# A change to a kernel

A Trainium2 kernel in Tile. Each change is traced through the code before it is run; then its result is given, and at the end why.

## The inputs

From the reference program:

~~~python
D_MODEL = 2048
BATCH = 1
SEQ = 256
DEPTH = 1
CHUNK = 64
Q_BLOCK = 128
EPS = 1e-6
DN_HEADS = 8
DN_DK = 128
DN_DV = 128
CONV_K = 4
FOX_HEADS = 8
FOX_DH = 128
DN_QK = DN_HEADS * DN_DK
DN_V = DN_HEADS * DN_DV
FOX_W = FOX_HEADS * FOX_DH
MIX_WIDTH = DN_V + FOX_W
CONV_CH = 2 * DN_QK + DN_V
IN_SIZES = (DN_QK, DN_QK, DN_V, DN_V, DN_HEADS, DN_HEADS, FOX_W, FOX_W, FOX_W, FOX_HEADS)
IN_WIDTH = 2 * DN_QK + 2 * DN_V + 2 * DN_HEADS + 3 * FOX_W + FOX_HEADS
N_GROUPS = 4
EXPERTS_PER_GROUP = 8
TOP_K = 2
D_EXPERT = 512
kernel_name = 'hybrid_deltanet_fox_hmoe_block'
_drawn_inputs = setup_inputs
def setup_inputs(seed: int = 0) -> dict:
    key = jax.random.key(seed)
    ks = jax.random.split(key, 24)
    f32 = jnp.float32
    L, D = DEPTH, D_MODEL
    nrm = lambda k_, shape, fan: jax.random.normal(k_, shape, f32) * (fan ** -0.5)
    dt = jax.random.uniform(ks[8], (L, DN_HEADS), f32, 0.001, 0.1)
    return {
        'x': jax.random.normal(ks[0], (BATCH, SEQ, D), f32),
        'c': jax.random.normal(ks[1], (BATCH, D), f32),
        'w_ada': nrm(ks[2], (L, D, 6 * D), D),
        'b_ada': 0.01 * jax.random.normal(ks[3], (L, 6 * D), f32),
        'norm1_g': 1.0 + 0.01 * jax.random.normal(ks[4], (L, D), f32),
        'w_in': nrm(ks[5], (L, D, IN_WIDTH), D),
        'conv_w': nrm(ks[6], (L, CONV_K, CONV_CH), CONV_K),
        'a_log': jnp.log(jax.random.uniform(ks[7], (L, DN_HEADS), f32, 1.0, 16.0)),
        'dt_bias': dt + jnp.log(-jnp.expm1(-dt)),
        'dn_onorm_g': 1.0 + 0.01 * jax.random.normal(ks[9], (L, DN_DV), f32),
        'fox_f_bias': jax.random.uniform(ks[10], (L, FOX_HEADS), f32, 1.0, 3.0),
        'w_out': nrm(ks[11], (L, MIX_WIDTH, D), MIX_WIDTH),
        'norm2_g': 1.0 + 0.01 * jax.random.normal(ks[12], (L, D), f32),
        'w_router_group': nrm(ks[13], (L, D, N_GROUPS), D),
        'b_router_group': 0.01 * jax.random.normal(ks[14], (L, N_GROUPS), f32),
        'w_router_expert': nrm(ks[15], (L, D, N_GROUPS * EXPERTS_PER_GROUP), D),
        'b_router_expert': 0.01 * jax.random.normal(ks[16], (L, N_GROUPS * EXPERTS_PER_GROUP), f32),
        'w1': nrm(ks[17], (L, N_GROUPS, EXPERTS_PER_GROUP, D, D_EXPERT), D),
        'w3': nrm(ks[18], (L, N_GROUPS, EXPERTS_PER_GROUP, D, D_EXPERT), D),
        'w2': nrm(ks[19], (L, N_GROUPS, EXPERTS_PER_GROUP, D_EXPERT, D), D_EXPERT),
        'final_g': 1.0 + 0.01 * jax.random.normal(ks[20], (D,), f32),
    }
def setup_inputs(seed=0):
    import zlib
    import numpy as np
    out = dict(_drawn_inputs(seed))
    spreads = {}
    factors = {'norm1_g': 3.947,
     'dn_onorm_g': 2.68,
     'norm2_g': 3.351,
     'b_router_group': 32.671,
     'b_router_expert': 3.198,
     'final_g': 32.804}
    for name, (base, spread) in spreads.items():
        noise = np.random.default_rng([zlib.crc32(name.encode()), seed]).standard_normal(out[name].shape)
        drawn = base * np.exp(spread * noise) if base else spread * noise
        out[name] = __import__('jax').numpy.asarray(drawn.astype(out[name].dtype))
    for name, factor in factors.items():
        out[name] = (out[name] * factor).astype(out[name].dtype)
    return out
~~~

## The kernel

This version passes the check below. Parts that the changes do not touch are left out, as marked.

~~~python
from contextlib import ExitStack
import concourse.bass as bass
import concourse.tile as tile
from concourse import mybir
from concourse._compat import with_exitstack
F32 = mybir.dt.float32
FR = mybir.dt.float32r
BF = mybir.dt.bfloat16
I32 = mybir.dt.int32
AF = mybir.ActivationFunctionType
OP = mybir.AluOpType
AX = mybir.AxisListType
PSUM = bass.MemoryType.PSUM
P = 128
D = 2048
T = 256
NJ = D // P
IN_W = 7192
ADA_W = 6 * D
NE = 32
DE = 512
EPS = 1e-6
BIG = 1.0e30
SLOTS = 64
RB = 9
RC = 8
GA = 1
WB = 5
LW1 = 2
# ... lines 30 to 35 stand in the diff
PN = 0
PD = 0
PH = 0
PC = 0
PF = 0
LP = (1024,)
NF = 2
AHEAD = 2
ADA_GAP = -23.0
C_LOAD = 1.28
C_ADA = 0.86
C_STEP = 2.7
C_HEAD = 0.27
NS = 10
KQ = 4
MAN = ''
MAN1 = 'PS'
YO = 4
YR = 3
C_INIT = 5.0
ORDER = (0, 1, 2, 3, 4, 5, 6)
JORD = (0, 1, 2, 3)
DB = 4
SY = 1
YD = 2
Y2 = 2
CB = 4
# ... lines 63 to 69 stand in the diff
CAP = SLOTS
O_QA, O_KA, O_VA, O_ZA, O_AB, O_QB, O_KB, O_VB, O_F = 0, 1024, 2048, 3072, 4096, 4112, 5136, 6160, 7184
EARLY_COLS = (O_KA, O_QA, O_VA, O_ZA, O_ZA + 512, O_VB, O_VB + 512)
# ... lines 73 to 79 stand in the diff
    f = np.arange(P)[None, :]
    k = np.zeros((P, C_W), np.float32)
    k[:, C_ID:C_ID + P] = p == f
    k[:, C_TRI:C_TRI + P] = f >= p
    k[:, C_STR:C_STR + P] = f > p
    k[:, C_NEG:C_NEG + P] = np.where(f < p, -BIG, 0.0)
    k[:, C_FOX:C_FOX + P] = np.where(f > p, -BIG, 0.0)
    k[:, C_FOX + 2 * P:C_FOX + 3 * P] = np.where(f > p, -BIG, 0.0)
    k[:, C_LEV:C_LEV + P] = p // 16 == f // 16
    for i in range(1, 3):
        b = 8 << i
        k[:, C_LEV + i * P:C_LEV + (i + 1) * P] = (p // (2 * b) == f // (2 * b)) & (p // b % 2 == 0) & (f // b % 2 == 1)
    c = np.arange(32)[None, :]
    k[:, C_STK:C_STK + 32] = p % 32 == c
# ... lines 94 to 97 left out
S_DT, S_AL, S_FB, S_RG, S_RE, S_DN, S_W = 0, 8, 16, 24, 28, 60, 188
@with_exitstack
def block_kernel(ctx: ExitStack, tc: tile.TileContext, x, w_mod, w_gate, w_in, w_ab, w_out, w_router, w1, w3, w2,
                 vecs, rows, small, consts, out, dbg=None):
# ... lines 102 to 106 left out
    cp = ctx.enter_context(tc.tile_pool(name="cp", bufs=1))
    V = cp.tile([P, V_W], F32, name="V")
    SM = cp.tile([P, S_W], F32, name="SM")
    KC = cp.tile([P, C_LATE], F32, name="KC")
    MOD = cp.tile([P, 3, 512], F32, name="MOD")
    nc.sync.dma_start(V, vecs)
    nc.scalar.dma_start(KC, consts[:, 0:C_LATE])
    ident = KC[:, C_ID:C_ID + P]
    strict = KC[:, C_STR:C_STR + P]
    ones = cp.tile([P, P], F32, name="ones")
    nc.vector.memset(ones, 1.0)
# ... lines 118 to 121 left out
    nc.gpsimd.memset(MOD, 0.0)
    hst = ExitStack()
    hpool = hst.enter_context(tc.tile_pool(name="hpool", bufs=1, side="right"))
    wst = ExitStack()
    fst = ExitStack()
    fr = fst.enter_context(tc.tile_pool(name="fr", bufs=1))
    fw = fst.enter_context(tc.tile_pool(name="fw", bufs=1))
    fm = fst.enter_context(tc.tile_pool(name="fm", bufs=1))
    ps_acc = wst.enter_context(tc.tile_pool(name="ps_acc", bufs=4, space=PSUM))
    ps_ada = wst.enter_context(tc.tile_pool(name="ps_ada", bufs=1, space=PSUM))
    front = ExitStack()
    ps_s = front.enter_context(tc.tile_pool(name="ps_s", bufs=3, space=PSUM))
    kp = front.enter_context(tc.tile_pool(name="kp", bufs=1))
    pst1 = ExitStack()
    p1 = pst1.enter_context(tc.tile_pool(name="p1", bufs=1))
    def slot(name, dt=F32):
# ... lines 138 to 152 stand in the diff
    nc.vector.scalar_tensor_tensor(sc_t, sc_t, 1.0, V[:, V_C:V_C + NJ], op0=OP.add, op1=OP.mult)
    nc.vector.tensor_scalar(sc_t, sc_t, 0.5, None, op0=OP.mult)
    cbc = p1.tile([P, NJ, 32], F32, name="cbc")
    nc.vector.tensor_copy(cbc, sc_t[:, :, None].to_broadcast([P, NJ, 32]))
    def rsq(dst, ss, scale, n, e=nhalf):
        nc.gpsimd.tensor_scalar(dst, ss, scale, EPS, op0=OP.mult, op1=OP.add)
        nc.gpsimd.tensor_tensor(dst, dst, e[:, :n], op=OP.pow)
    dummy = fw.tile([P, 1024], F32, name="dummy", tag="wL", bufs=3)
    ssx = cp.tile([P, 2], F32, name="ssx")
    ssp = cp.tile([P, 2, 2], F32, name="ssp")
    for t in range(2):
        for u in range(2):
            nc.scalar.activation(dummy, xq[t][u], AF.Square, accum_out=ssp[:, t, u:u + 1])
    nc.vector.tensor_reduce(ssx, ssp, axis=AX.X, op=OP.add)
    rx = cp.tile([P, 2], F32, name="rx")
    rsq(rx, ssx, 1.0 / D, 2)
    xT = [slot("xT").rearrange("p (j t) -> p j t", j=4) for _ in range(4)]
# ... lines 170 to 172 left out
    def x_transpose(j):
        pt = ps_s.tile([P, T], F32, name="pt", tag="s")
        for t in range(2):
            nc.tensor.transpose(pt[:, t * P:(t + 1) * P], xq[t][j // 8][:, j % 8 * P:(j % 8 + 1) * P], ident)
        nc.scalar.activation(xT[j // 4][:, j % 4], pt, AF.Copy)
    def ada_load(g, n, q):
        wt = p1.tile([P, 4, 512], F32, name="mt", tag="mt", bufs=R1)
        nc.sync.dma_start(wt, w_mod[g, n, q])
        return wt
    M1 = cp.tile([P, 2, NJ], F32, name="M1")
    hH = hpool.tile([P, NJ, T], FR, name="hH")
    hL = hpool.tile([P, NJ, T], FR, name="hL")
    def ada_dve(wt, acc, q):
        for i in range(4):
            j = 4 * q + i
            if j == 0:
                nc.vector.tensor_scalar(acc, wt[:, i], sc_t[:, j:j + 1], None, op0=OP.mult)
            else:
                nc.vector.scalar_tensor_tensor(acc, wt[:, i], sc_t[:, j:j + 1], acc, op0=OP.mult, op1=OP.add)
    def mod_T(n):
        ps = ps_ada.tile([P, 512], F32, name="ada", tag="ada")
        mrow = p1.tile([P, 512], F32, name="mrow", tag="mrow", bufs=2)
        arow = p1.tile([P, 512], F32, name="arow", tag="arow", bufs=2)
        for q in range(4):
            wt = ada_load(0, n, q)
            ada_dve(wt, arow, q)
            yield 1
            wt = ada_load(1, n, q)
            for i in range(4):
                nc.tensor.matmul(ps[32 * i:32 * i + 32], cbc[:, 4 * q + i, :], wt[:, i],
                                 start=q == 0, stop=q == 3, tile_position=(0, 32 * i))
            if q == 3:
                nc.scalar.activation(mrow, ps, AF.Copy)
                rows_1[n] = (mrow, arow)
            yield 1
    rows_1 = {}
    def mod_fin(n):
        src = rows_1[n]
        pt = ps_s.tile([P, 2, 4], F32, name="ptm", tag="s")
        for k, row, sel in ((1, src[0], kc(C_STK, 1)), (0, src[1], ones[:, 0:1])):
            for b in range(4):
                nc.tensor.matmul(pt[:, k, b:b + 1], row[:, b * P:(b + 1) * P], sel, start=True, stop=True)
        d = M1[:, :, 4 * n:4 * n + 4]
        nc.vector.tensor_tensor(d, pt, V[:, V_SH:V_SH + 32].rearrange("p (k j) -> p k j", k=2)[:, :, 4 * n:4 * n + 4],
                                op=OP.add)
        d = d[:, 1]
        nc.vector.scalar_tensor_tensor(d, d, 1.0, V[:, V_N1 + 4 * n:V_N1 + 4 * n + 4], op0=OP.add, op1=OP.mult)
        for j in range(4 * n, 4 * n + 4):
            hf = p1.tile([P, T], F32, name="hf", tag="hf", bufs=3)
            nc.scalar.activation(hf, xT[n][:, j - 4 * n], AF.Identity, scale=M1[:, 1, j:j + 1], bias=M1[:, 0, j:j + 1])
            nc.scalar.activation(hH[:, j], hf, AF.Copy)
            nc.vector.tensor_tensor(hL[:, j], hf, hH[:, j].bitcast(F32), op=OP.subtract)
    clock = [0.0, 0.0]
    mod_col = {2: 0, 4: 1, 3: 2, 5: 2}
    ada_todo = [(g, j) for g in (2, 4, 3, 5) for j in range(NJ)]
    ada_got = []
    ada_ps = []
    def ada_get():
        g, j = ada_todo.pop(0)
        wt = fp.tile([P, D], F32, name="at", tag="at", bufs=ARB)
# ... lines 233 to 249 stand in the diff
            (nc.scalar, nc.gpsimd, nc.sync)[PQ].dma_start(S2, m[0:P:32].rearrange("i (q j) -> i q j", j=NJ))
            (nc.scalar, nc.gpsimd, nc.sync)[PQ].dma_start(m[0:P:32], rows[:, 3])
        done.add(("ada", g))
    def ada_some(k):
        for _ in range(k):
            if ada_todo:
                ada_get()
            if len(ada_got) > ALAG or (ada_got and not ada_todo):
                ada_use()
    urgent, heads, active, lazy = [], [], [], []
    done = set()
    def early_(gen, off):
        while True:
            if off:
                with tc.high_priority(off):
                    r = next(gen, None)
            else:
                r = next(gen, None)
# ... lines 268 to 270 left out
    def pump():
        if urgent and next(urgent[0], None) is None:
            urgent.pop(0)
        while len(active) < NF:
# ... lines 275 to 278 left out
            active.append(ready[0][1])
        for _ in range(min(HP, len(active))):
            g = active.pop(0)
            r = next(g, None)
            if r is not None:
                active.append(g)
                clock[0] += r
        for g in list(lazy):
            if next(g, None) is None:
                lazy.remove(g)
# ... lines 289 to 292 left out
        while not all(k in done for k in keys):
# ... lines 294 to 301 left out
    def w_load():
        src, c0, j0 = w_todo.pop(0)
        raw = fr.tile([P, 2, 512], F32, name="wr", tag="wr", bufs=WB)
        clock[1] += C_LOAD
        nc.sync.dma_start(raw, src[c0, j0 // 2])
        w_raw.append((j0, raw))
    def w_next():
        while len(w_ready) <= AHEAD and (w_raw or w_todo):
# ... lines 310 to 314 left out
            nc.scalar.activation(H, rw, AF.Copy)
# ... lines 316 to 322 left out
            w_ready.append((j0, H, L))
        return w_ready.pop(0)
    def acc_pair(pool, tag):
        return [pool.tile([P, 512], F32, name="acc", tag=tag) for _ in range(2)]
# ... lines 327 to 331 left out
    def step(acc, form, lh, ll, first, last, before=None):
        acc = halves(acc, form)
        for _ in range(2):
            j0, H, L = w_next()
            clock[0] += C_STEP
            if before:
                before(j0)
            for a, (wt, hs) in enumerate(((H, lh), (H, ll), (L, lh))):
                for j in (j0, j0 + 1):
                    ht = hs[j // 4][:, j % 4]
                    st, sp_ = j == first and a == 0, j == last and a == 2
                    if form == "T":
                        for b in range(4):
                            nc.tensor.matmul(acc[b], wt[:, j - j0, b * P:(b + 1) * P], ht,
                                             start=st and b % 2 == 0, stop=sp_, skip_group_check=True)
                    else:
                        for t in range(2):
                            nc.tensor.matmul(acc[t], ht[:, t * P:(t + 1) * P], wt[:, j - j0], start=st, stop=sp_)
                if b_now[0] == 3:
                    ada_n()
                pump()
    def ada_n():
        while ada_todo and clock[1] + ADA_GAP < clock[0]:
# ... lines 355 to 361 stand in the diff
    def proj(form, lh=None, ll=None, before=None):
        acc = acc_pair(ps_acc, "acc")
        for q in range(4):
            step(acc, form, lh or hHb, ll or hLb, 0, NJ - 1, before)
            ada_n()
        if form == "T":
            return acc
        drain_urgent()
        return acc
    wab = p1.tile([P, NJ, 32], F32, name="wab")
    nc.gpsimd.memset(wab, 0.0)
    order = ExitStack()
    ET = mybir.EngineType
    EM = dict(P=ET.PE, D=ET.DVE, A=ET.Activation, G=ET.Pool, S=ET.SP)
    if MAN1:
        order.enter_context(tc.manual_schedule(engines={EM[k] for k in MAN1}))
    acc_k = acc_pair(ps_acc, "acc")
    rot = [acc_pair(ps_acc, "acc"), acc_pair(ps_s, "s")]
    spill = {}
    def spilled(name, c, b, acc):
        form = "T" if c < 3 else "B"
        step(acc, form, hHb, hLb, 4 * b, 4 * b + 3)
        if b == 0:
            spill[name] = slot("spill")
        for u in range(2):
            sl = spill[name][:, u * 512:(u + 1) * 512]
            if b == 0:
                nc.scalar.activation(sl, acc[u], AF.Copy)
# ... lines 390 to 401 stand in the diff
        for c in range(7):
            for _ in range(MP[c]):
                next(m)
            if c == 6:
                mod_fin(b + 1)
            if c == 0:
                step(acc_k, "T", hHb, hLb, 0, NJ - 1)
            else:
# ... lines 410 to 416 stand in the diff
    if ms:
        order2.enter_context(tc.manual_schedule(engines=ms))
    b_now[0] = 3
    gp = ps_s.tile([P, T], F32, name="gp", tag="s")
    for j in range(NJ):
        i = j % 4
        for hi, hp in enumerate((hH, hL)):
            nc.tensor.matmul(gp[32 * i:32 * i + 32], wab[:, j], hp[:, j].bitcast(F32),
                             start=j < 4 and hi == 0, stop=j >= NJ - 4 and hi == 1, tile_position=(0, 32 * i))
    gs = kp.tile([P, T], F32, name="gs")
    nc.scalar.activation(gs, gp, AF.Copy)
    pst1.close()
    fp = front.enter_context(tc.tile_pool(name="fp", bufs=1, reuse_waits="tile"))
# ... lines 430 to 444 left out
    nc.scalar.activation(pick, ident[0:32, 0:8], AF.Copy)
    def row_bcast(ps, hd, c0, n, stop):
        for a, g in enumerate((growH, growL)):
            nc.tensor.matmul(ps, pick[:, hd:hd + 1].to_broadcast([32, P]), g[:, c0:c0 + n], start=a == 0,
                             stop=stop and a == 1, skip_group_check=True)
    s_count = [0]
    def s_tile(shape, name):
        s_count[0] += 1
        if s_count[0] % 4 == 0 and SA:
            return ps_ada.tile(shape, F32, name=name, tag="ada")
        return ps_s.tile(shape, F32, name=name, tag="s")
    def gates():
# ... lines 457 to 464 left out
        for t in range(2):
            nc.vector.tensor_tensor(W[:, t, 0:8], G[:, t, 0:8], SM[:, S_DT:S_DT + 8], op=OP.add)
            nc.vector.tensor_tensor(W[:, t, 8:16], G[:, t, 16:24], SM[:, S_FB:S_FB + 8], op=OP.add)
        nc.vector.tensor_scalar(W[:, :, 8:16], W[:, :, 8:16], -1.0, None, op0=OP.mult)
        nc.vector.tensor_scalar(dnh, SM[:, S_DN:S_DN + P], 0.5, None, op0=OP.mult)
# ... lines 470 to 474 left out
        nc.scalar.activation(al, SM[:, S_AL:S_AL + 8], AF.Exp)
        nc.scalar.activation(eb, G[:, :, 8:16], AF.Exp, scale=-1.0)
        nc.scalar.activation(E1, W, AF.Abs)
        nc.scalar.activation(E1, E1, AF.Exp, scale=-1.0)
# ... lines 479 to 492 left out
        for _ in range(8):
            yield 1
        pg = s_tile([P, 2, 2, 32], "pg")
        for t in range(2):
            nc.tensor.matmul(pg[:, 0, t], triu, gl[:, t], start=True, stop=True)
            nc.tensor.matmul(pg[:, 1, t], ones, gl[:, t], start=True, stop=True)
# ... lines 499 to 501 left out
        pr = s_tile([P, 2, T], "pr")
        for t in range(2):
            nc.tensor.matmul(pr[0:32, 0, t * P:(t + 1) * P], gl[:, t], triu, start=True, stop=True)
        nc.tensor.matmul(pr[0:32, 1, 0:P], lf[:, 0], triu, start=True, stop=True)
        nc.tensor.matmul(pr[0:32, 1, P:], lf[:, 0], ones, start=True, stop=False)
        nc.tensor.matmul(pr[0:32, 1, P:], lf[:, 1], triu, start=False, stop=True)
        for c0, src in ((0, pr[0:32, 0]), (256, pr[0:32, 1, 0:P]), (384, pr[0:32, 1])):
            n = src.shape[-1]
            nc.scalar.activation(growH[:, c0:c0 + n], src, AF.Copy)
            nc.vector.tensor_tensor(growL[:, c0:c0 + n], src, growH[:, c0:c0 + n].bitcast(F32), op=OP.subtract)
        done.add("gates")
        yield 1
    def head_data(name, w, bufs):
        return fp.tile([P, w, T], F32, name=name, tag=name, bufs=bufs)
    def conv_silu(ps, blk, dst):
        acc = dst
        cw = V[:, V_CW:V_CW + 96]
        nc.scalar.activation(acc, ps, AF.Copy, scale=cw[:, 72 + blk:73 + blk])
        for s in range(1, 4):
            tap = (3 - s) * 24 + blk
            nc.vector.scalar_tensor_tensor(acc[:, s:], ps[:, :T - s], cw[:, tap:tap + 1], acc[:, s:],
                                           op0=OP.mult, op1=OP.add)
        th = fp.tile([P, T], F32, name="cth", tag="cth", bufs=CB)
        nc.scalar.activation(th, acc, AF.Tanh, scale=0.5)
        nc.vector.scalar_tensor_tensor(dst, th, 1.0, acc, op0=OP.add, op1=OP.mult)
    live = {"kq": 0, "dec": 0, "vT": 0, "ev": 0}
# ... lines 528 to 536 left out
    def evac(acc, scale=1.0):
# ... lines 538 to 558 left out
    def z_gen(gr):
        for t in range(2):
            g = spill[f"z{gr}"][:, t * 512:(t + 1) * 512].rearrange("p (h d) -> p h d", h=4)
            gz[gr, t] = g
            for u in range(2):
                zs = g[:, 2 * u:2 * u + 2]
                th = fp.tile([P, 2, P], F32, name="zth", tag="cth", bufs=CB)
# ... lines 566 to 570 left out
    def dn_group(gr):
# ... lines 572 to 576 left out
        def norms():
            yield from wait_for("gates", ("kq", gr, 0), ("kq", gr, 1))
            for h in range(4):
                pt = s_tile([P, 2, 2, P], "ptk")
# ... lines 581 to 610 left out
    def dn_pre(gr, br2s):
# ... lines 612 to 655 left out
        for _ in range(YD):
# ... lines 657 to 667 left out
        for i in (1, 0):
            n = 3 - i
            r = 17 * i + 1
            xs = Xd[:, :, 16 * (i + 1):64].rearrange("p q (k c) -> p q c k", c=16)[:, :, i + 1:4]
# ... lines 672 to 688 left out
        for _ in range(Y2):
# ... lines 690 to 692 left out
    def dn_head(gr, hd, vs, sqs, sq2, hx):
# ... lines 694 to 699 left out
        pt = s_tile([P, 2, P], "ptm2")
# ... lines 701 to 703 left out
        nc.scalar.activation(Mt, pt, AF.Copy, scale=-1.0)
# ... lines 705 to 760 left out
        on = fp.tile([P, 2, P], F32, name="on", tag="on", bufs=2)
# ... lines 762 to 767 left out
        for _ in range(YO):
# ... lines 769 to 771 left out
        for _ in range(YO):
# ... lines 773 to 806 left out
        for _ in range(YF):
# ... lines 808 to 840 left out
    for c in ORDER:
        acc = proj("T")
# ... lines 843 to 855 left out
    xp = ctx.enter_context(tc.tile_pool(name="xp", bufs=1, side="right", reuse_waits="tile"))
    X2 = xp.tile([P, 2, D], F32, name="X2")
# ... lines 858 to 861 left out
    cof = xp.tile([P, 2, NE], F32, name="cof")
# ... lines 863 to 867 left out
    acc = proj("B", mixH, mixL, flush)
# ... lines 869 to 872 left out
    hq = ctx.enter_context(tc.tile_pool(name="hq", bufs=1, side="right", reuse_waits="tile"))
    h2p = hq.tile([P, 2, NJ, P], F32, name="h2p")
    ring2 = ctx.enter_context(tc.tile_pool(name="ring2", bufs=RB, side="right", reuse_waits="tile"))
    lst = ExitStack()
    wp = lst.enter_context(tc.tile_pool(name="wp", bufs=1, side="right", reuse_waits="tile"))
    ps_w = lst.enter_context(tc.tile_pool(name="ps_w", bufs=1, space=PSUM, reuse_waits="tile"))
    wqs = ExitStack()
    wq = wqs.enter_context(tc.tile_pool(name="wq", bufs=1, reuse_waits="tile"))
# ... lines 881 to 897 left out
    def mix_out(n, acc, g1b, G2b):
        xg = [wq.tile([P, 512], F32, name="xg", tag="xg", bufs=2) for _ in range(2)]
        for t in range(2):
            xs = X2[:, t, n * 512:(n + 1) * 512]
# ... lines 902 to 908 left out
        for _ in range(OY):
            yield 1
        for k2 in range(2):
            pt = ps_w.tile([P, 2, T], F32, name="ptr", tag="w", bufs=2)
# ... lines 913 to 919 left out
            for a in range(2):
                m = 4 * n + 2 * k2 + a
                nc.tensor.matmul(pre[64 * a:64 * a + 36], WR[:, m], xt[:, a], start=m < 2, stop=m >= NJ - 2,
                                 tile_position=(0, 64 * a))
            yield 1
    for n in range(4):
        g1b = bcast(wq.tile([P, 512], F32, name="g1b", tag="g1b", bufs=2), MOD[:, 0], n)
        G2b = bcast(wq.tile([P, 512], F32, name="G2b", tag="G2b", bufs=2), MOD[:, 1], n)
        if n:
            acc = proj("B", mixH, mixL)
        urgent.append(mix_out(n, acc, g1b, G2b))
        if n == 1:
            pc = ps_w.tile([P, 2, 64], F32, name="pc", tag="w", bufs=2)
            for j in range(NJ):
                nc.tensor.matmul(pc[0:1, 0, 0:36], S2[:, j:j + 1], WP[:, j], start=j == 0, stop=j == NJ - 1)
            cr = wp.tile([1, 36], F32, name="cr")
            nc.scalar.activation(cr, pc[0:1, 0, 0:36], AF.Copy)
            nc.tensor.matmul(pc[:, 1, 0:36], ones[0:1], cr, start=True, stop=True)
            con = wp.tile([P, 36], F32, name="con")
            nc.vector.tensor_tensor(con, pc[:, 1, 0:36], SM[:, S_RG:S_RG + 36], op=OP.add)
    nc.scalar.dma_start(MOD[0:P:32, 1], rows[:, 5])
    while lazy or urgent:
# ... lines 942 to 945 left out
    ring3 = est.enter_context(tc.tile_pool(name="ring3", bufs=RC, reuse_waits="tile"))
    ep = est.enter_context(tc.tile_pool(name="ep", bufs=1, reuse_waits="tile"))
    r2 = xp.tile([P, 2], F32, name="r2")
    nc.vector.tensor_reduce(r2, sp, axis=AX.X, op=OP.add)
    rsq(r2, r2, 1.0 / D, 2)
    R = wp.tile([P, 2, 36], F32, name="R")
    nc.scalar.activation(rs[0:36], pre[0:36], AF.Copy)
# ... lines 953 to 956 left out
    for t in range(2):
        nc.vector.scalar_tensor_tensor(R[:, t], rq[:, t], r2[:, t:t + 1], con, op0=OP.mult, op1=OP.add)
    dump("X2", X2)
    dump("h2p", h2p)
    dump("R", R)
    def col(name, n=1, dt=F32):
        return ep.tile([P, 2, n], dt, name=name)
    def first_max(v, n, name):
        mx = col("mx" + name)
        nc.vector.tensor_reduce(mx, v, axis=AX.X, op=OP.max)
        c = col("c" + name, n)
        nc.vector.tensor_tensor(c, v, mx.to_broadcast([P, 2, n]), op=OP.is_ge)
        nc.vector.scalar_tensor_tensor(c, c, -100.0, KC[:, None, C_IO:C_IO + n].to_broadcast([P, 2, n]),
                                       op0=OP.mult, op1=OP.add)
        mi = col("mi" + name)
        nc.vector.tensor_reduce(mi, c, axis=AX.X, op=OP.min)
        nc.vector.tensor_tensor(c, c, mi.to_broadcast([P, 2, n]), op=OP.is_equal)
# ... lines 974 to 976 left out
    eg = col("eg", 4)
    nc.vector.tensor_tensor(eg, GLv, mxg.to_broadcast([P, 2, 4]), op=OP.subtract)
    nc.scalar.activation(eg, eg, AF.Exp)
    pgr = col("pgr")
    nc.vector.tensor_reduce(pgr, eg, axis=AX.X, op=OP.add)
    el4 = ep.tile([P, 2, 4, 8], F32, name="el4")
    ohb = ohg[:, :, :, None].to_broadcast([P, 2, 4, 8])
    nc.vector.tensor_tensor(el4, R[:, :, 4:36].rearrange("p t (g e) -> p t g e", g=4), ohb, op=OP.mult)
    el = col("el", 8)
    nc.vector.tensor_reduce(el, el4.rearrange("p t g e -> p t e g"), axis=AX.X, op=OP.add)
    mx1, oh1 = first_max(el, 8, "a")
    el2 = col("el2", 8)
    nc.vector.scalar_tensor_tensor(el2, oh1, -BIG, el, op0=OP.mult, op1=OP.add)
    mx2, oh2 = first_max(el2, 8, "b")
    ed = col("ed")
    nc.vector.tensor_tensor(ed, mx2, mx1, op=OP.subtract)
    nc.scalar.activation(ed, ed, AF.Exp)
    sw = col("sw")
# ... lines 995 to 997 left out
    sel8 = col("sel8", 8)
    nc.vector.tensor_tensor(sel8, oh1, oh2, op=OP.add)
    sel = ep.tile([P, 2, 4, 8], F32, name="sel")
    nc.vector.tensor_tensor(sel, ohb, sel8[:, :, None, :].to_broadcast([P, 2, 4, 8]), op=OP.mult)
    pk = ps_w.tile([P, 3, NE], F32, name="pk", tag="w", bufs=2)
    sels = sel.rearrange("p t g e -> p t (g e)")
    nc.tensor.matmul(pk[:, 0], strict, sels[:, 0], start=True, stop=True)
    nc.tensor.matmul(pk[:, 1], ones, sels[:, 0], start=True, stop=False)
    nc.tensor.matmul(pk[:, 1], strict, sels[:, 1], start=False, stop=True)
    nc.tensor.matmul(pk[:, 2], ones, sels[:, 0], start=True, stop=False)
    nc.tensor.matmul(pk[:, 2], ones, sels[:, 1], start=False, stop=True)
    nc.vector.tensor_tensor(oh1, oh1, sw.to_broadcast([P, 2, 8]), op=OP.mult)
    nc.vector.tensor_tensor(oh2, oh2, ed.to_broadcast([P, 2, 8]), op=OP.mult)
    nc.vector.tensor_tensor(oh1, oh1, oh2, op=OP.add)
    nc.vector.tensor_tensor(comb.rearrange("p t (g e) -> p t g e", g=4), ohb,
                            oh1[:, :, None, :].to_broadcast([P, 2, 4, 8]), op=OP.mult)
    okm = col("okm", NE)
    nc.vector.tensor_scalar(okm, pk[:, 0:2], float(CAP), None, op0=OP.is_lt)
    nc.vector.tensor_tensor(cof, comb, okm, op=OP.mult)
    nc.vector.tensor_tensor(cof, comb, cof, op=OP.subtract)
    nc.vector.tensor_tensor(okm, okm, sels, op=OP.mult)
    nc.vector.scalar_tensor_tensor(posm, pk[:, 0:2], 1.0, okm, op0=OP.add, op1=OP.mult)
    nc.vector.tensor_scalar(posm, posm, -1.0, None, op0=OP.add)
    mc = ep.tile([P, 1], F32, name="mc")
    nc.vector.tensor_reduce(mc, pk[:, 2], axis=AX.X, op=OP.max)
    nc.vector.tensor_copy(cnt, mc)
    dump("comb", comb)
    dump("posm", posm)
    lst.close()
    wst.close()
    sf = xp.tile([P, 2, 4], F32, name="sf")
    ps_h = est.enter_context(tc.tile_pool(name="ps_h", bufs=2, space=PSUM, reuse_waits="tile"))
    ps_o = est.enter_context(tc.tile_pool(name="ps_o", bufs=4, space=PSUM, reuse_waits="tile"))
    ps_g = est.enter_context(tc.tile_pool(name="ps_g", bufs=2, space=PSUM, reuse_waits="tile"))
    ring_n = [0]
# ... lines 1033 to 1043 stand in the diff
    w1_r = w1.rearrange("e (p j) f -> e p j f", j=NJ)
    w3_r = w3.rearrange("e (p j) f -> e p j f", j=NJ)
    w2_r = w2.rearrange("e (c p) d -> e p c d", p=P)
# ... lines 1047 to 1101 stand in the diff
        nc.vector.tensor_tensor(oh, iota[:, None, None, :].to_broadcast([P, 2, 2, SLOTS]),
                                posm[:, :, e0:e0 + 2, None].to_broadcast([P, 2, 2, SLOTS]), op=OP.is_equal)
        ohr = ep.tile([P, 2, 2, SLOTS], F32, name="ohr", tag="ohr", bufs=1)
        nc.vector.tensor_tensor(ohr.rearrange("p t a s -> p t (a s)"), oh.rearrange("p t a s -> p t (a s)"),
                                r2[:, :, None].to_broadcast([P, 2, 2 * SLOTS]), op=OP.mult)
        ohw = ep.tile([P, 2, 2, SLOTS], F32, name="ohw", tag="ohw", bufs=2)
        nc.vector.tensor_tensor(ohw, oh, comb[:, :, e0:e0 + 2, None].to_broadcast([P, 2, 2, SLOTS]), op=OP.mult)
        return ohr, ohw
    def gather(ohr, heT, j4):
        pg_ = ps_g.tile([P, 4, P], F32, name="pgt", tag="g")
        for jj in range(4):
            for t in range(2):
                nc.tensor.matmul(pg_[:, jj], h2p[:, t, 4 * j4 + jj], ohr[:, t], start=t == 0, stop=t == 1)
        nc.vector.tensor_tensor(heT[:, 4 * j4:4 * j4 + 4], pg_,
                                S2[:, 4 * j4:4 * j4 + 4, None].to_broadcast([P, 4, P]), op=OP.add)
    def he_tile():
        return ep.tile([P, NJ, P], F32, name="heT", tag="heT", bufs=2)
    def up(pr, heT, first=None):
        e0 = 2 * pr
        h1 = ps_h.tile([P, 512], F32, name="h1", tag="h")
        h3 = ps_h.tile([P, 512], F32, name="h3", tag="h")
        for q in range(4):
            if first and q < 3:
                gather(first, heT, q + 1)
            for hx, wr in ((h1, w1_r), (h3, w3_r)):
                wt = []
                for i in range(2):
                    tl = ring2_tile().rearrange("p (j f) -> p j f", j=4)
                    nc.sync.dma_start(tl, wr[e0 + i, :, 4 * q:4 * q + 4])
                    wt.append(tl)
                for jj in range(4):
                    j = 4 * q + jj
                    for i in range(2):
                        nc.tensor.matmul(hx[64 * i:64 * i + 64], heT[:, j, 64 * i:64 * i + 64], wt[i][:, jj],
                                         start=j == 0, stop=j == NJ - 1, tile_position=(0, 64 * i))
        th = ep.tile([P, 512], F32, name="eth", tag="eth", bufs=1)
        nc.scalar.activation(th, h1, AF.Tanh, scale=0.5)
        nc.vector.scalar_tensor_tensor(th, th, 1.0, h1, op0=OP.add, op1=OP.mult)
        nc.vector.scalar_tensor_tensor(th, th, 0.5, h3, op0=OP.mult, op1=OP.mult)
        return th
    def turn(th, ohw):
        pt = ps_g.tile([P, 4, P], F32, name="pht", tag="g")
        for c in range(4):
            nc.tensor.transpose(pt[:, c], th[:, c * P:(c + 1) * P], ident)
        hT = ep.tile([P, 4, P], F32, name="hidT", tag="hidT", bufs=1)
        nc.scalar.activation(hT, pt, AF.Copy)
        pw = ps_g.tile([P, 2, P], F32, name="pwt", tag="g")
        for t in range(2):
            nc.tensor.transpose(pw[:, t], ohw[:, t].rearrange("p a b -> p (a b)"), ident)
        ow = ep.tile([P, 2, P], F32, name="ow", tag="ow", bufs=1)
# ... lines 1152 to 1158 stand in the diff
    gather(route[0], heT, 0)
    for pr in range(NE // 2):
        e0 = 2 * pr
        last = pr == NE // 2 - 1
        th = up(pr, heT, None if pr else route[0])
        if not last:
            coming = routes(pr + 1)
            heT = he_tile()
            for j4 in range(4):
                gather(coming[0], heT, j4)
        else:
            w2t = [ring2.tile([P, 2048], F32, name="r2t", tag="r2t").rearrange("p (c f) -> p c f", c=4)
                   for _ in range(8)]
            for n in range(4):
                for cs in (slice(0, 2), slice(2, 4)):
                    for i in range(2):
# ... lines 1175 to 1181 stand in the diff
            route = coming
        po = [ps_o.tile([P, 512], F32, name="po", tag="o") for _ in range(4)]
        ob = ep.tile([P, D], F32, name="ob", tag="ob", bufs=1)
        def scatter(t, n):
            py = ps_g.tile([P, 512], F32, name="py", tag="g")
            nc.tensor.matmul(py, ow[:, t], ob[:, n * 512:(n + 1) * 512], start=True, stop=True)
            xs = X2[:, t, n * 512:(n + 1) * 512]
            nc.vector.tensor_tensor(xs, xs, py, op=OP.add)
            return xs
        def scale_out(n):
            nc.vector.tensor_tensor(ob[:, n * 512:(n + 1) * 512], po[n], g2b[n], op=OP.mult)
        if not last:
            for c in range(4):
                wt = []
                for i in range(2):
                    tl = ring2_tile()
                    nc.sync.dma_start(tl, w2_r[e0 + i, :, c])
                    wt.append(tl)
                for n in range(4):
                    for i in range(2):
                        nc.tensor.matmul(po[n][64 * i:64 * i + 64], hT[:, c, 64 * i:64 * i + 64],
                                         wt[i][:, n * 512:(n + 1) * 512], start=c == 0, stop=c == 3,
                                         tile_position=(0, 64 * i))
            if pr == 0:
                g2t = ep.tile([P, 2048], F32, name="g2b", tag="g2b", bufs=1)
                g2b += [bcast(g2t[:, n * 512:(n + 1) * 512], MOD[:, 2], n) for n in range(4)]
            for n in range(4):
                scale_out(n)
# ... lines 1210 to 1215 stand in the diff
                    for i in range(2):
                        nc.tensor.matmul(po[n][64 * i:64 * i + 64], hT[:, c, 64 * i:64 * i + 64], w2t[2 * n + i][:, c],
                                         start=c == 0, stop=c == 3, tile_position=(0, 64 * i))
                scale_out(n)
                for t in range(2):
                    xs = scatter(t, n)
                    sqf = ep.tile([P, 512], F32, name="sqf", tag="eth", bufs=1)
                    nc.scalar.activation(sqf, xs, AF.Square, accum_out=sf[:, t, n:n + 1])
                    if n < 3:
                        nc.gpsimd.tensor_tensor(xs, xs, fgb[n], op=OP.mult)
    rf = xp.tile([P, 2], F32, name="rf")
    nc.vector.tensor_reduce(rf, sf, axis=AX.X, op=OP.add)
    rsq(rf, rf, 1.0 / D, 2)
    for t in range(2):
        for n in range(4):
            xs = X2[:, t, n * 512:(n + 1) * 512]
            if n == 3:
                nc.vector.scalar_tensor_tensor(xs, xs, rf[:, t:t + 1], fgb[n], op0=OP.mult, op1=OP.mult)
            elif n % 2:
                nc.vector.tensor_scalar(xs, xs, rf[:, t:t + 1], None, op0=OP.mult)
            else:
                nc.scalar.activation(xs, xs, AF.Copy, scale=rf[:, t:t + 1])
            if n % 2:
                nc.sync.dma_start(out[0, t * P:(t + 1) * P, (n - 1) * 512:(n + 1) * 512],
                                  X2[:, t, (n - 1) * 512:(n + 1) * 512])
    order3.close()
    est.close()
_OUTS = [((1, 256, 2048), 'float32')]
def host_layout(inp):
# ... lines 1245 to 1247 left out
    vecs = np.concatenate([g['c'].reshape(NJ, P).T, g['norm1_g'].reshape(NJ, P).T,
                           g['conv_w'].reshape(4 * 24, P).T, b6[0].T, b6[1].T], axis=1)
    r6 = g['b_ada'].reshape(6, 4, 512)
    rows = np.stack([r6[2], r6[4], r6[3], r6[5], g['norm2_g'].reshape(4, 512), g['final_g'].reshape(4, 512)], axis=1)
    small = np.concatenate([g[n].reshape(-1) for n in ('dt_bias', 'a_log', 'fox_f_bias', 'b_router_group',
                                                       'b_router_expert', 'dn_onorm_g')])
    ada = g['w_ada'][0].reshape(NJ, P, 6, D)
    w_mod = ada[:, :, 0:2].reshape(4, 4, P, 2, 4, 512).transpose(3, 4, 0, 2, 1, 5)
    w_gate = ada[:, :, 2:6].transpose(2, 0, 1, 3)
    wi = g['w_in'][0].reshape(NJ // 2, 2, P, IN_W)
    w_in = np.stack([wi[:, :, :, c:c + 512].transpose(0, 2, 1, 3) for c in EARLY_COLS + LATE_COLS])
    w_ab = np.concatenate([wi[:, :, :, O_AB:O_AB + 16], wi[:, :, :, O_F:O_F + 8]], axis=3)
    w_ab = w_ab.transpose(2, 0, 1, 3).reshape(P, NJ, 24)
    w_out = g['w_out'][0].reshape(NJ // 2, 2, P, 4, 512).transpose(3, 0, 2, 1, 4)
    wr = np.concatenate([g['w_router_group'][0], g['w_router_expert'][0]], axis=1)
    return {
        'x': g['x'][0], 'w_mod': w_mod, 'w_gate': w_gate, 'w_in': w_in, 'w_ab': w_ab, 'w_out': w_out, 'w_router': np.stack([wr.reshape(NJ, P, 36).transpose(1, 0, 2), wr.reshape(P, NJ, 36)], axis=1),
        'w1': g['w1'].reshape(NE, D, DE), 'w3': g['w3'].reshape(NE, D, DE), 'w2': g['w2'].reshape(NE, DE, D),
        'vecs': vecs, 'rows': rows, 'small': small, 'consts': shape_constants(),
    }
def kernel(**inputs):
# ... lines 1269 to 1275 left out
    for name, a in host_layout(inputs).items():
        a = _np.ascontiguousarray(a)
        arrays[f"in_{name}_dram"] = a
        args.append(nc.dram_tensor(f"in_{name}_dram", a.shape, _mybir.dt.from_np(a.dtype), kind="ExternalInput").ap())
    for i, (shape, dtype) in enumerate(_OUTS):
        dt = _mybir.dt.from_np(_np.dtype(dtype))
        args.append(nc.dram_tensor(f"out_{i}_dram", shape, dt, kind="ExternalOutput").ap())
# ... lines 1283 to 1286 left out
~~~

## The check

Each version is built for the chip and then run in the instruction-level simulator with its race detector on. The run must end, and the outputs must be finite and agree with the reference within bounds. A version can fail by a data race, a semaphore race, a deadlock, NaN or inf, wrong values, a read of memory that it has not written, or a refusal by the build. The simulator fills memory that was never written with NaN and refuses most reads of bytes that still belong to an earlier tile. Tile gives a tile its slot at its first write; tiles of one tag take their slots in the order in which the code first writes them, while other ready work may be reordered; a deadlock over slots is found when the kernel is built.

## Change 1, to the kernel above

~~~diff
--- before.py
+++ after.py
@@ -30,6 +30,7 @@
 MP = (2, 2, 1, 1, 1, 1, 0)
 ARB = 3
 ALAG = 2
+AY = 4
 R1 = 4
 PQ = 2
 PG = 0
@@ -63,7 +64,7 @@
 HP = 1
 DQ = 0
 EV = 4
-OVP = 8
+OVP = 2
 SA = 0
 YF = 3
 OY = 4
@@ -73,7 +74,7 @@
 LATE_COLS = (O_KA + 512, O_QA + 512, O_VA + 512, O_QB, O_KB, O_QB + 512, O_KB + 512)
 N_EARLY = len(EARLY_COLS)
 C_ID, C_STR, C_IO, C_STK, C_TRI, C_NEG, C_FOX, C_LEV = 0, 128, 256, 320, 352, 480, 608, 992
-C_LATE, C_W = 320, 992 + 3 * 128
+C_LATE, C_W = 352, 992 + 3 * 128
 def shape_constants():
     import numpy as np
     p = np.arange(P)[:, None]
@@ -138,15 +139,18 @@
         return fm.tile([P, 1024], dt, name=name, tag="s4", bufs=NS)
     K = kp.tile([P, C_W - C_LATE], F32, name="K")
     def kc(c0, n):
+        if c0 < C_LATE:
+            return KC[:, c0:c0 + n]
         return K[:, c0 - C_LATE:c0 - C_LATE + n]
     triu = kc(C_TRI, P)
     xq = [[slot("xq") for u in range(2)] for t in range(2)]
     for t in range(2):
         for u in range(2):
             nc.scalar.dma_start(xq[t][u], x[t * P:(t + 1) * P, u * 1024:(u + 1) * 1024])
-    nc.scalar.dma_start(K, consts[:, C_LATE:])
-    nc.scalar.dma_start(SM, small.partition_broadcast(P))
-    nc.scalar.dma_start(MOD[0:P:32], rows[:, 0:3])
+    def late_loads():
+        nc.sync.dma_start(K, consts[:, C_LATE:])
+        nc.sync.dma_start(SM, small.partition_broadcast(P))
+        nc.sync.dma_start(MOD[0:P:32], rows[:, 0:3])
     S2 = cp.tile([P, NJ], F32, name="S2")
     sc_t = cp.tile([P, NJ], F32, name="sc_t")
     nc.scalar.activation(sc_t, V[:, V_C:V_C + NJ], AF.Tanh, scale=0.5)
@@ -233,17 +237,29 @@
         clock[1] += 2 * C_LOAD
         nc.sync.dma_start(wt, w_gate[g - 2, j])
         ada_got.append((g, j, wt))
+    def ada_strips(ps, col, wt, start, stop):
+        for n in range(4):
+            nc.tensor.matmul(ps[32 * n:32 * n + 32], col.to_broadcast([P, 32]), wt[:, n * 512:n * 512 + 512],
+                             start=start, stop=stop, tile_position=(0, 32 * n))
+        clock[0] += C_ADA
     def ada_use():
         g, j, wt = ada_got.pop(0)
         if j == 0:
-            ada_ps[:] = [ps_ada.tile([P, 512], F32, name="ada2", tag="ada")]
-        ps = ada_ps[0]
-        for n in range(4):
-            nc.tensor.matmul(ps[32 * n:32 * n + 32], sc_t[:, j:j + 1].to_broadcast([P, 32]), wt[:, n * 512:n * 512 + 512],
-                             start=j == 0, stop=j == NJ - 1, tile_position=(0, 32 * n))
-        clock[0] += C_ADA
-        if j < NJ - 1:
-            return
+            ada_ps[:] = [ps_ada.tile([P, 512], F32, name="ada2", tag="ada"),
+                         fp.tile([P, D], F32, name="aacc", tag="aacc", bufs=1)]
+        ps, acc = ada_ps
+        if j % 2 == 0:
+            ada_strips(ps, sc_t[:, j:j + 1], wt, j == 0, False)
+        elif j == 1:
+            nc.vector.tensor_scalar(acc, wt, sc_t[:, j:j + 1], None, op0=OP.mult)
+        else:
+            nc.vector.scalar_tensor_tensor(acc, wt, sc_t[:, j:j + 1], acc, op0=OP.mult, op1=OP.add)
+        if j == NJ - 1:
+            lazy.append(ada_sum(g, ps, acc))
+    def ada_sum(g, ps, acc):
+        for _ in range(AY):
+            yield 1
+        ada_strips(ps, ones[:, 0:1], acc, False, True)
         m = MOD[:, mod_col[g]]
         nc.vector.tensor_tensor(m, ps, m, op=OP.add)
         if g == 3:
@@ -355,7 +371,8 @@
             ada_some(1)
     def ada_finish(g):
         while ("ada", g) not in done:
-            ada_some(1)
+            if ada_got:
+                ada_some(1)
             pump()
     hHb = [hH[:, 4 * b:4 * b + 4] for b in range(4)]
     hLb = [hL[:, 4 * b:4 * b + 4] for b in range(4)]
@@ -390,12 +407,16 @@
             else:
                 nc.vector.tensor_tensor(sl, sl, acc[u], op=OP.add)
     early = ("k", "q", "v", "z0", "z1", "vb0", "vb1")
-    for _ in mod_T(0):
-        pass
-    for j in range(NJ):
-        x_transpose(j)
+    m = mod_T(0)
+    for q in range(4):
+        next(m)
+        next(m)
+        if q in (1, 2):
+            for j in range(8 * q - 8, 8 * q):
+                x_transpose(j)
     mod_fin(0)
     n_rot = 0
+    late_loads()
     for b in range(3):
         b_now[0] = b
         m = mod_T(b + 1)
@@ -410,7 +431,7 @@
                 spilled(early[c], c, b, rot[n_rot % 2])
                 n_rot += 1
         if b == 1:
-            nc.scalar.dma_start(wab[:, :, 0:24], w_ab)
+            nc.sync.dma_start(wab[:, :, 0:24], w_ab)
     order.close()
     order2 = ExitStack()
     ms = {EM[k] for k in MAN}
@@ -1033,11 +1054,10 @@
     def ring2_tile():
         n = ring_n[0]
         ring_n[0] += 1
-        if RB + RC <= n < RB + RC + 3:
-            tag, bufs = (("heT", 2), ("ob", 1), ("g2b", 1))[n - RB - RC]
-            return ep.tile([P, 2048], F32, name="r4t", tag=tag, bufs=bufs)
+        if RB + RC <= n < RB + RC + 2:
+            return ep.tile([P, 2048], F32, name="r4t", tag=("ob", "g2b")[n - RB - RC], bufs=1)
         if n >= RB + RC:
-            n -= 3
+            n -= 2
         if n % (RB + RC) >= RB:
             return ring3.tile([P, 2048], F32, name="r3t", tag="r3t")
         return ring2.tile([P, 2048], F32, name="r2t", tag="r2t")
@@ -1047,55 +1067,49 @@
     iota = KC[:, C_IO:C_IO + SLOTS]
     def overflow():
         most = nc.values_load(cnt[0:1, 0:1], min_val=0, max_val=T)
-        with tc.If(most > CAP):
-            dr = ep.tile([P, 2, P], F32, name="dr", tag="oh", bufs=1)
+        with tc.If(most > CAP, preferred_fallthrough_block=False):
             for t in range(2):
-                nc.vector.tensor_scalar(dr[:, t], ident, r2[:, t:t + 1], None, op0=OP.mult)
-            hv = [ep.tile([P, 8, T], F32, name="hv", tag="heT", bufs=2) for _ in range(2)]
-            for j in range(0, NJ, 2):
-                pt = ps_g.tile([P, 2, T], F32, name="pth", tag="g")
-                for a in range(2):
-                    for t in range(2):
-                        nc.tensor.matmul(pt[:, a, t * P:(t + 1) * P], h2p[:, t, j + a], dr[:, t], start=True, stop=True)
-                nc.vector.tensor_tensor(hv[j // 8][:, j % 8:j % 8 + 2], pt,
-                                        S2[:, j:j + 2, None].to_broadcast([P, 2, T]), op=OP.add)
-            with tc.For_i(0, NE, 1) as e:
-                hp = [[ps_o.tile([P, 512], F32, name="hx", tag="o") for t in range(2)] for m in range(2)]
-                for m, wr in enumerate((w1_r, w3_r)):
-                    for q in range(4):
-                        tl = ring3.tile([P, 2048], F32, name="r3t", tag="r3t").rearrange("p (j f) -> p j f", j=4)
-                        nc.sync.dma_start(tl, wr[bass.ds(e, 1), :, 4 * q:4 * q + 4].rearrange("o p j f -> p (o j) f"))
-                        for jj in range(4):
-                            j = 4 * q + jj
-                            for t in range(2):
-                                nc.tensor.matmul(hp[m][t], hv[j // 8][:, j % 8, t * P:(t + 1) * P], tl[:, jj],
-                                                 start=j == 0, stop=j == NJ - 1)
-                hT = ep.tile([P, 4, T], F32, name="vhT", tag="ob", bufs=1)
-                for t in range(2):
-                    th = ep.tile([P, 512], F32, name="vth", tag="eth", bufs=1)
-                    nc.scalar.activation(th, hp[0][t], AF.Tanh, scale=0.5)
-                    nc.vector.scalar_tensor_tensor(th, th, 1.0, hp[0][t], op0=OP.add, op1=OP.mult)
-                    nc.vector.scalar_tensor_tensor(th, th, 0.5, hp[1][t], op0=OP.mult, op1=OP.mult)
-                    nc.vector.tensor_scalar(th, th, cof[:, t, bass.ds(e, 1)], None, op0=OP.mult)
-                    pt = ps_g.tile([P, 4, P], F32, name="vpt", tag="g")
-                    for c in range(4):
-                        nc.tensor.transpose(pt[:, c], th[:, c * P:(c + 1) * P], ident)
-                    nc.scalar.activation(hT[:, :, t * P:(t + 1) * P], pt, AF.Copy)
-                wt = []
-                for c in range(4):
-                    tl = ring3.tile([P, 2048], F32, name="r3t", tag="r3t").rearrange("p (o d) -> p o d", o=1)
-                    nc.sync.dma_start(tl, w2_r[bass.ds(e, 1), :, c].rearrange("o p d -> p o d"))
-                    wt.append(tl)
+                overflow_half(t)
+    def overflow_half(t):
+        dr = ep.tile([P, P], F32, name="dr", tag="oh", bufs=1)
+        nc.vector.tensor_scalar(dr, ident, r2[:, t:t + 1], None, op0=OP.mult)
+        hv = ep.tile([P, NJ, P], F32, name="hv", tag="heT", bufs=2)
+        for j4 in range(4):
+            pt = ps_g.tile([P, 4, P], F32, name="pth", tag="g")
+            for a in range(4):
+                nc.tensor.matmul(pt[:, a], h2p[:, t, 4 * j4 + a], dr, start=True, stop=True)
+            nc.vector.tensor_tensor(hv[:, 4 * j4:4 * j4 + 4], pt,
+                                    S2[:, 4 * j4:4 * j4 + 4, None].to_broadcast([P, 4, P]), op=OP.add)
+        with tc.For_i(0, NE, 1) as e:
+            hp = [ps_o.tile([P, 512], F32, name="hx", tag="o") for m in range(2)]
+            for m, wr in enumerate((w1_r, w3_r)):
+                for q in range(4):
+                    tl = ep.tile([P, 4, 512], F32, name="vw", tag="ob", bufs=1)
+                    nc.gpsimd.dma_start(tl, wr[bass.ds(e, 1), :, 4 * q:4 * q + 4].rearrange("o p j f -> p (o j) f"))
+                    for jj in range(4):
+                        j = 4 * q + jj
+                        nc.tensor.matmul(hp[m], hv[:, j], tl[:, jj], start=j == 0, stop=j == NJ - 1)
+            hT = ep.tile([P, 4, P], F32, name="vhT", tag="hidT", bufs=1)
+            th = ep.tile([P, 512], F32, name="vth", tag="eth", bufs=1)
+            nc.scalar.activation(th, hp[0], AF.Tanh, scale=0.5)
+            nc.vector.scalar_tensor_tensor(th, th, 1.0, hp[0], op0=OP.add, op1=OP.mult)
+            nc.vector.scalar_tensor_tensor(th, th, 0.5, hp[1], op0=OP.mult, op1=OP.mult)
+            nc.vector.tensor_scalar(th, th, cof[:, t, bass.ds(e, 1)], None, op0=OP.mult)
+            pt = ps_g.tile([P, 4, P], F32, name="vpt", tag="g")
+            for c in range(4):
+                nc.tensor.transpose(pt[:, c], th[:, c * P:(c + 1) * P], ident)
+            nc.scalar.activation(hT, pt, AF.Copy)
+            py = [ps_o.tile([P, 512], F32, name="vpy", tag="o") for n in range(4)]
+            for c in range(4):
+                tl = ep.tile([P, 1, 2048], F32, name="vw", tag="ob", bufs=1)
+                nc.gpsimd.dma_start(tl, w2_r[bass.ds(e, 1), :, c].rearrange("o p d -> p o d"))
                 for n in range(4):
-                    for t in range(2):
-                        py = ps_g.tile([P, 512], F32, name="vpy", tag="g")
-                        for c in range(4):
-                            nc.tensor.matmul(py, hT[:, c, t * P:(t + 1) * P], wt[c][:, 0, n * 512:(n + 1) * 512],
-                                             start=c == 0, stop=c == 3)
-                        vy = ep.tile([P, 512], F32, name="vy", tag="eth", bufs=1)
-                        nc.vector.tensor_tensor(vy, py, g2b[n], op=OP.mult)
-                        xs = X2[:, t, n * 512:(n + 1) * 512]
-                        nc.vector.tensor_tensor(xs, xs, vy, op=OP.add)
+                    nc.tensor.matmul(py[n], hT[:, c], tl[:, 0, n * 512:(n + 1) * 512], start=c == 0, stop=c == 3)
+            for n in range(4):
+                vy = ep.tile([P, 512], F32, name="vy", tag="eth", bufs=1)
+                nc.vector.tensor_tensor(vy, py[n], g2b[n], op=OP.mult)
+                xs = X2[:, t, n * 512:(n + 1) * 512]
+                nc.vector.tensor_tensor(xs, xs, vy, op=OP.add)
     def routes(pr):
         e0 = 2 * pr
         oh = ep.tile([P, 2, 2, SLOTS], F32, name="oh", tag="oh", bufs=1)
@@ -1152,7 +1166,7 @@
         nc.scalar.activation(ow, pw, AF.Copy)
         return hT, ow
     order3 = ExitStack()
-    order3.enter_context(tc.manual_schedule(engines={ET.PE, ET.SP}))
+    order3.enter_context(tc.manual_schedule(engines={ET.PE}))
     g2b = []
     route = routes(0)
     heT = he_tile()
@@ -1175,7 +1189,6 @@
                         nc.sync.dma_start(w2t[2 * n + i][:, cs], w2_r[e0 + i, :, cs, n * 512:(n + 1) * 512])
         hT, ow = turn(th, route[1])
         if last:
-            overflow()
             fgt = ep.tile([P, 2048], F32, name="fgb", tag="heT", bufs=2)
             fgb = [bcast(fgt[:, n * 512:(n + 1) * 512], MOD[:, 1], n) for n in range(4)]
         else:
@@ -1210,6 +1223,8 @@
             for t in range(2):
                 for n in range(4):
                     scatter(t, n)
+            if pr == OVP:
+                overflow()
         else:
             for n in range(4):
                 for c in range(4):
~~~

### Trace

1. The hunks in order.
- `AY = 4` is new; `OVP` goes from 8 to 2.
- `C_LATE` 320 to 352: `C_STK` moves from `K` into `KC`; `kc` gains a branch.
- Loads of `K`, `SM`, `MOD` move into `late_loads` on the sync queue.
- `ada_use`: even j on PE into PSUM tag "ada", odd j on VectorE into new `aacc` [128, 2048] fp32; the closing matmul and the `MOD` update move to the lazy generator `ada_sum`.
- `ada_finish` calls `ada_some(1)` only `if ada_got`.
- `mod_T(0)` is stepped 8 times, interleaved with `x_transpose`.
- The `wab` load moves to sync.
- `ring2_tile` borrows "ob" and "g2b" only.
- `overflow` splits per half t; tags "oh", "heT", "ob", "hidT", "eth", "o", "g"; weights by gpsimd DMA.
- `order3` drops SP; `overflow()` moves from the last pair to `pr == OVP`.

2. Constants. `C_STK` = 320 < 352, so `kc(C_STK, 1)` reads `KC[:, 320:321]`, written by `dma_start(KC, consts[:, 0:C_LATE])`. `triu` = `kc(352, P)` = `K[:, 0:128]`. `K` is 1376 − 352 = 1024 wide. Of the constant tiles, `mod_fin(0)`, which precedes `late_loads()`, reads only `KC`, `V`, `ones`. Printed readers of `K`, `SM` and `MOD` sit in `gates`, `ada_sum` and later, all traced after `late_loads()`. `memset(MOD, 0.0)` still comes first.

3. `mod_T(0)` yields twice per q, 8 in all; the 8th follows `rows_1[n] = (mrow, arow)`, so `mod_fin(0)` finds its entry. q=1 transposes j 0..7, q=2 j 8..15: all 16 are written before the first `xT` read. The sync queue is in manual order (`MAN1 = 'PS'`); of the late loads only that of `MOD` waits on a memset, which waits on nothing, and all three issue behind the loads of `mod_T(0)`.

4. The ada arithmetic. j=0 has `start=True`, j=2..14 accumulate. j=1 overwrites `acc`, j=3..15 add. `ada_sum` multiplies by `ones[:, 0:1]` broadcast to [128, 32], which sums `acc` over partitions into strip 32n with `start=False`. The total covers all 16 j. Each strip is its own quadrant; the Trainium skill, PSUM — Partial Sum Buffer, states that groups in different quadrants of a bank are independent. The sum is correct while no other start lands in that bank.

5. Does the next group's j=0 get traced before `ada_sum` of the previous group ends? "ada" has one slot. The new tile's first write needs the old tile released, which needs `tensor_tensor(m, ps, m)`. With `MAN = ''` the engines in this phase are free to reorder, and the old tile's remaining work depends on nothing of the new group. `fp` slot "aacc" behaves likewise: g+1's j=1 waits for the `ada_sum` matmuls. "at" slots (3) held by g+1 j=0,1,2 are not needed by `ada_sum`. No cycle appears in these lines. With `SA = 0`, `s_tile` never takes "ada".

6. Does `ada_finish` end at trace time? `ada_use` runs when `len(ada_got) > 2` or `ada_todo` is empty, so after the first load `ada_got` holds 2 entries until the list runs out; the guard `if ada_got` is then true. Once both are empty, `pump()` steps `lazy` 5 times and `done.add(("ada", g))` fires. If `ada_finish` were reached before any load, it would spin; its call sites are left out. The 8 KiB that `aacc` adds to `fp` cannot be totalled, since most of that pool is left out.

7. The ring. RB+RC = 17. n=0..8 take "r2t", 9..16 "r3t", 17 "ob", 18 "g2b", n=19 becomes 17, 17 % 17 = 0, "r2t". Each pair takes 16 tiles in `up` plus 8 for w2, so pair 0 uses n=0..23 and n=17, 18 are w2 tiles for c=0,i=1 and c=1,i=0. The Python call `ob = ep.tile(...)` comes earlier, but its first write is `scale_out`, after the r4t load and its matmuls. `g2t` is written after the same matmuls. Both single slots pass in write order.

8. Tags live across the `If` at pr=2. The block is scheduled as one unit after the scatters of pair 2.
- "heT" (2 slots): pair 2's tile is finished by `up(2)`; pair 3's tile, gathered earlier, stays live. `hv` [128, 16, 128] takes the freed slot. One tile per half, so half 1 reuses it after half 0's loop.
- "oh": last read by `ohr` and `ohw` in `routes(3)`, before the block; `dr` may take it.
- "ob": released after the scatters. "hidT": released after the w2 matmuls. "eth": after `turn`.
- "g" and "o": `py` and `po` are all read before the block.
- `ohw` of pair 3 and the ring tiles are not requested inside, so prefetched weights for pair 3 block nothing.

9. Slot count inside the loop. "o" has 4 slots; 6 tiles are declared. `hp[0]`, `hp[1]` take two and are last read by the `th` ops. `py[0..3]` are first written by matmuls that read `hT`, which depends on `th`, so both `hp` are already releasable. `vw` in the single "ob" slot: c=0 load, four matmuls into all four `py`, release, c=1 load. `vy` needs "eth": `th` is released after the transposes. The chain closes each trip.

10. Values in the block. `pt[:, a]` are four single matmuls of 128 columns in one 2 KiB bank, each start and stop, so nothing accumulates across them. `hv[:, j]` pairs with `w1_r` row j as in `gather`. `g2b` was filled at pr=0, `cof`, `cnt`, `r2`, `S2` before the experts. `X2` additions at pr=2 precede the squares of the last pair; addition order alone changes. The body runs only when some count exceeds 64, against a mean of 512/32 = 16; a group bias of about 0.33 spread may not reach it. Gpsimd operands are DRAM and SBUF only, fp32 to fp32.

11. Builder points. `preferred_fallthrough_block=False` is a new keyword; the Trainium skill does not say whether it is accepted. The `If` now sits mid-sequence under a PE-only manual order: PE instructions after it belong to pair 3 and depend on nothing the block withholds. With SP free, ring loads still first-write their tags in code order, and each that reuses a slot waits on matmuls earlier in PE order.

12. Weighing. No printed line gives a certain fault. The open risks, by order met: a refusal for space with `aacc` or for the new keyword; a slot deadlock from the deferred `ada_sum` or the mid-loop `If`; a late `MOD` or `S2` read in unseen lines. The riskiest new access is the `start=False` matmul into `ps` in `ada_sum`, closed by the single "ada" slot, which holds the next group's start until `tensor_tensor(m, ps, m)` has read it. The forecast is a pass, with moderate confidence.

Verdict before the run: it passes the check (chance of passing: 60 in 100).

### Result

The version deadlocked.

~~~text
DeadlockException: Deadlock detected!
Tile hv_7157 (needed by I-7154, BassTileConditionalBlock from kernel.py::1070) is waiting for a slot of tag 'heT' of pool 'ep' (bufs=2); only 1 of that tag's slots is held (by heT_7006), but this control-flow block can't start until as many are free as its body uses.
Tile r2t_7605 (needed by I-7606, InstDMACopy from kernel.py::1211) is waiting for a slot of tag 'r2t' (without tag= or offset=, a tile's tag is its name) of pool 'ring2' (bufs=9); all of that tag's slots are held by r2t_7439, r2t_7441, r2t_7451, r2t_7453, r2t_7463, r2t_7465, r2t_7475, r2t_7525, r2t_7603.
Tile r3t_7681 (needed by I-7682, InstDMACopy from kernel.py::1144) is waiting for a slot of tag 'r3t' (without tag= or offset=, a tile's tag is its name) of pool 'ring3' (bufs=8); all of that tag's slots are held by r3t_7477, r3t_7487, r3t_7489, r3t_7499, r3t_7501, r3t_7511, r3t_7513, r3t_7523.
If the tiles on a line above must be live at the same time, raise bufs= for their tag or give some of them another tag.
  line 1298, in kernel: with _tile.TileContext(nc) as tc:
~~~

## Trying a fix

The first line of the message gives the cause: the conditional block of `overflow` waits for tag "heT" with `bufs=2`; one slot is held by heT_7006, and the block needs as many free as its body uses. That body calls `overflow_half` twice, each call making an `hv`, hence two. Step 8 counted one slot reused after half 0's loop, but the entry test wants both free at once. Moving the call to `pr == OVP` set it off: `gather(coming[0], heT, j4)` has already filled pair 3's tile, and its last readers are the matmuls of `up(3)`, behind the block on the manually ordered PE. The r2t and r3t lines are weight loads stuck behind those matmuls. A repair can make the body need one "heT" slot: one `hv`, shared by both halves. A third slot would cost 8 KiB per partition.

~~~diff
--- before.py
+++ after.py
@@ -1069,10 +1069,10 @@
         most = nc.values_load(cnt[0:1, 0:1], min_val=0, max_val=T)
         with tc.If(most > CAP, preferred_fallthrough_block=False):
+            hv = ep.tile([P, NJ, P], F32, name="hv", tag="heT", bufs=2)
             for t in range(2):
-                overflow_half(t)
-    def overflow_half(t):
+                overflow_half(t, hv)
+    def overflow_half(t, hv):
         dr = ep.tile([P, P], F32, name="dr", tag="oh", bufs=1)
         nc.vector.tensor_scalar(dr, ident, r2[:, t:t + 1], None, op0=OP.mult)
-        hv = ep.tile([P, NJ, P], F32, name="hv", tag="heT", bufs=2)
         for j4 in range(4):
             pt = ps_g.tile([P, 4, P], F32, name="pth", tag="g")
~~~

The body now uses one "heT" slot, the one that pair 2's tile leaves after `up(2)`, so heT_7006 may stay live. Half 1 rewrites `hv` after half 0's loop has read it, an order that Tile tracks on the one tile. No space is added. The other tags of the block are free once pair 2's scatters end. What remains is a second fault hidden by the build stop, in the block or in the ada path, which makes a pass likely but not certain. Chance of passing: 82 in 100.

The patched version passed the check.

The pass confirms that the block starts once its body asks for one "heT" slot; the patched version was not run on a chip. The patch cures the fault and keeps the moved `overflow()`, the two halves and the manual PE order. It gives up no overlap between the halves: the matmuls that fill half 1's `hv` come after half 0's loop in the code, and PE is in manual order. The pass does not show that the overflow branch was executed.

## Why change 1 failed

The deciding rule comes from the message: a control-flow block starts only when its whole body's demand for slots can be met, even where the tiles inside are used one after the other. Before the change `overflow()` stood under `if last:`, where no coming `heT` had been gathered, so both slots could drain and nothing behind the block was needed to free them.

On a chip. The build stops while the instructions are being ordered, so no program exists and nothing reaches a chip.

The trace in hindsight. Step 8 examined the right tag and noted that pair 3's tile stays live, then closed with "One tile per half, so half 1 reuses it after half 0's loop." It overlooked that the block can't start until as many slots are free as its body uses, although it had just said that the block "is scheduled as one unit".

Step 11 tested one direction only: "PE instructions after it belong to pair 3 and depend on nothing the block withholds". The block itself needed what those later matmuls release, so the two waits closed a cycle. That makes "No printed line gives a certain fault" in step 12 false: the two `hv` tiles, `bufs=2` and pair 3's gathered tile are all printed.

The counts in steps 2, 7 and 10 recount correctly. Step 6 miscounts: after the first load `ada_got` holds one entry, and two only from the second load on; the guard is true all the same. The other risks of step 12 (`aacc` space, the new keyword, `ada_sum`) stand unchanged in the patched version and were not faults in this check.

To carry over. When a `tc.If` block moves into the middle of a software-pipelined sequence, count per tag the tiles that its whole body declares, at most the tag's `bufs`, against the slots held across it. Then check whether the instructions that release a held slot must themselves come after the block, through the manual order of an engine or through a dependency on what the block does.
